# A change to a kernel

A Trainium2 kernel in Tile for eight cores. Each change is traced through the code before it is run; then its result is given, and at the end why.

## The inputs

From the reference program:

~~~python
D_MODEL = 1024
BATCH = 1
SEQ = 1024
DEPTH = 1
MEM_LEN = 256
HEAD_DIM = 64
NSA_HEADS = 16
NSA_KV_GROUPS = 4
NSA_HPG = NSA_HEADS // NSA_KV_GROUPS
CMP_LEN = 32
CMP_STRIDE = 16
CMP_HIDDEN = 256
SEL_BLOCK = 64
SEL_TOPK = 8
WINDOW = 512
Q_BLOCK = 128
ROPE_THETA = 500000.0
ROPE_DIM = HEAD_DIM // 4
RNN_WIDTH = D_MODEL
RNN_BLOCKS = 16
RNN_BLOCK_DIM = RNN_WIDTH // RNN_BLOCKS
CONV_WIDTH = 4
RGLRU_C = 8.0
XATTN_HEADS = 4
XATTN_WIDTH = XATTN_HEADS * HEAD_DIM
D_FF = 4 * D_MODEL
N_BRANCHES = 3
RMS_EPS = 1e-6
NSA_Q = NSA_HEADS * HEAD_DIM
NSA_KV = NSA_KV_GROUPS * HEAD_DIM
NSA_GATES = NSA_HEADS * 3
IN_WIDTHS = (NSA_Q, NSA_KV, NSA_KV, NSA_KV, NSA_KV, NSA_KV, NSA_KV, NSA_GATES,
             RNN_WIDTH, RNN_WIDTH, XATTN_WIDTH, N_BRANCHES * D_MODEL)
D_IN = sum(IN_WIDTHS)
kernel_name = "hybrid_nsa_rglru_gated_block"
~~~

The reference program's inputs, by name, type and shape, before any split over the cores:

~~~text
x: bfloat16 [1, 1024, 1024]
mem: bfloat16 [1, 256, 1024]
g_mix: bfloat16 [1, 1024]
w_in: bfloat16 [1, 1024, 7984]
cmp_pos_k: bfloat16 [1, 32, 64]
cmp_pos_v: bfloat16 [1, 32, 64]
w_cmp_k1: bfloat16 [1, 2048, 256]
w_cmp_k2: bfloat16 [1, 256, 64]
w_cmp_v1: bfloat16 [1, 2048, 256]
w_cmp_v2: bfloat16 [1, 256, 64]
conv_w: bfloat16 [1, 4, 1024]
conv_b: bfloat16 [1, 1024]
w_rg_a: bfloat16 [1, 16, 64, 64]
b_rg_a: bfloat16 [1, 1024]
w_rg_i: bfloat16 [1, 16, 64, 64]
b_rg_i: bfloat16 [1, 1024]
rg_lambda: bfloat16 [1, 1024]
g_mem: bfloat16 [1, 1024]
w_mem_kv: bfloat16 [1, 1024, 512]
w_xo: bfloat16 [1, 256, 1024]
w_o: bfloat16 [1, 1024, 1024]
g_mlp: bfloat16 [1, 1024]
w_up: bfloat16 [1, 1024, 4096]
w_down: bfloat16 [1, 4096, 1024]
g_final: bfloat16 [1024]
~~~

## The kernel

This version passes the check below. Parts that the changes do not touch are left out, as marked.

~~~python
import re
import numpy as np
import ml_dtypes
from concourse import mybir, bass
from concourse.libnrt import PhysicalAddress, get_dma_mask_from_physical, logical_to_physical_core_id
D_MODEL, SEQ, HD = 1024, 1024, 64
BF, F32, F32R = mybir.dt.bfloat16, mybir.dt.float32, mybir.dt.float32r
ACT = mybir.ActivationFunctionType
ALU = mybir.AluOpType
AX = mybir.AxisListType
NEG = -1.0e30
EPS = 1e-6
OFF_KC, OFF_VC, OFF_KS, OFF_VS, OFF_KW, OFF_VW = 1024, 1280, 1536, 1792, 2048, 2304
OFF_G, OFF_XR, OFF_GR, OFF_QX, OFF_M = 2560, 2608, 3632, 4656, 4912
K = 1024
LAG = dict(PE=(197, 0), DVE=(155, 127), ACT=(145, 34), Pool=(90, 105), SP=(190, 190))
BOOST = {"c0": 25100, "c1": 84100, "c2": -2900, "c3": 67800, "cmp": 17500, "gate": -36500, "kq": -9800, "lam": 105300, "rnn": 3200, "s0": 43800, "s1": 47900, "s2": 44500, "s3": 43000, "val": -108900, "w0": 69300, "w1": -5900, "w2": 75400, "w3": 28200, "x": -11400, "xat": 400}
class Tl:
    def __init__(self, make, space, shape, dt, lo, hi, tag):
        self.make, self.space, self.shape, self.dt = make, space, tuple(shape), dt
        self.lo, self.hi, self.tag = lo, hi, tag
        self.real = None
        self.acc = []
        self.left = 0
    def get(self):
        if self.real is None:
            self.real = self.make()
        return self.real
    def __getitem__(self, idx):
        return Lz(self, (), self.shape, None)[idx]
def _span(i, n):
    if isinstance(i, int):
        return (i, i + 1), None
    if isinstance(i, slice) and all(v is None or isinstance(v, int) for v in (i.start, i.stop, i.step)):
        r = range(*i.indices(n))
        return (r[0], r[-1] + 1), len(r)
    return (0, n), i.size
class Lz:
    def __init__(self, tl, ops, shape, box):
        self.tl, self.ops, self.shape, self.box = tl, ops, tuple(shape), box
    def _with(self, op, shape, box=None):
        return Lz(self.tl, self.ops + (op,), shape, box or self.box)
    def __getitem__(self, idx):
        idx = idx if isinstance(idx, tuple) else (idx,)
        if idx == (slice(None),):
            idx = (slice(None),) * len(self.shape)
        idx = idx + (slice(None),) * (len(self.shape) - len(idx))
        sp = [_span(i, n) for i, n in zip(idx, self.shape)]
        box = None if self.box else tuple(a for a, _ in sp)
        return self._with(("i", idx), [n for _, n in sp if n is not None], box)
    def rearrange(self, pat, **kw):
        left, right = [re.findall(r"\([^)]*\)|\S+", t) for t in pat.split("->")]
        size = dict(kw)
        for tok, n in zip(left, self.shape):
            names = tok.strip("()").split()
            known = int(np.prod([size[a] for a in names if a in size]))
            for a in names:
                if a not in size:
                    size[a] = n // known
        shape = [int(np.prod([size[a] for a in tok.strip("()").split()])) for tok in right]
        return self._with(("r", pat, kw), shape)
    def unsqueeze(self, d):
        return self._with(("u", d), self.shape[:d] + (1,) + self.shape[d:])
    def to_broadcast(self, shape):
        return self._with(("b", shape), shape)
    def bitcast(self, dt):
        return self._with(("c", dt), self.shape)
    def get(self):
        v = self.tl.get()
        for op in self.ops:
            if op[0] == "i":
                v = v[op[1]]
            elif op[0] == "r":
                v = v.rearrange(op[1], **op[2])
            elif op[0] == "u":
                v = v.unsqueeze(op[1])
            elif op[0] == "b":
                v = v.to_broadcast(op[1])
            else:
                v = v.bitcast(op[1])
        return v
    @property
    def n(self):
        return int(np.prod(self.shape[1:]))
class Op:
    def __init__(self, eng, calls, cost, deps, prio):
        self.eng, self.calls, self.cost, self.deps, self.prio = eng, calls, cost, deps, prio
        self.tls = {}
class Plan:
    def __init__(self, psum_bufs):
        self.ops = []
        self.eager = False
        self.psum_bufs = psum_bufs
        self.sb = []
        self.boost = 0
        self.cls = "load"
    def engine(self, name, real):
        plan = self
        class E:
            def __getattr__(_, meth):
                return lambda *a, **k: plan.call(name, real, meth, a, k)
        return E()
    @staticmethod
    def cost(name, meth, a, k, out, ins):
# ... lines 105 to 115 left out
        if name == "ACT":
            ap = 210 * isinstance(k.get("scale"), Lz) + 75 * isinstance(k.get("bias"), Lz)
            return 70 + 0.83 * n + (170 if k.get("accum_out") is not None else ap)
        if name == "DVE":
            if meth in ("tensor_copy", "tensor_scalar", "memset"):
# ... lines 121 to 127 left out
            return 70 + 1.06 * per * n
        if k.get("op") == ALU.pow:
            return 300 + 160 * n
        return 100 + n * (2.25 if meth == "tensor_tensor" else 1.0)
    def any(self, engs, meth, out, **k):
        alts = []
        for e in engs:
            if e == "ACT":
                m, kk = ("copy", k) if meth == "tensor_copy" else ("mul", dict(in_=k["in0"], mul=k["scalar1"]))
                alts.append((e, self.real[e], m, (), dict(out=out, **kk)))
            else:
                alts.append((e, self.real[e], meth, (), dict(out=out, **k)))
        self.call(*alts[0], alts=alts)
    def call(self, name, real, meth, a, k, alts=None):
        if self.eager:
            g = lambda v: v.get() if isinstance(v, (Lz, Tl)) else v
            return getattr(real, meth)(*[g(v) for v in a], **{q: g(v) for q, v in k.items()})
        out = k["out"] if "out" in k else a[0]
        args = [v for v in a[(0 if "out" in k else 1):]] + [v for q, v in k.items() if q not in ("out", "accum_out")]
        ins = [v for v in args if isinstance(v, Lz)]
        writes = [v for v in (out, k.get("accum_out")) if isinstance(v, Lz)]
        cost = self.cost(name, meth, a, k, out, ins)
        if name == "PE" and self.cls == "cmp" and out.n == 64:
            cost = 48
        i = len(self.ops)
        if name == "PE" and self.ops:
            last = self.ops[-1]
# ... lines 155 to 157 left out
        for v, w in [(v, False) for v in ins] + [(v, True) for v in writes]:
# ... lines 159 to 162 left out
            if tl.space == "sb" and w:
# ... lines 164 to 166 left out
                for o in tl.over:
                    deps.update(j for j, _, _ in o.acc if j != i)
        if i == len(self.ops):
            op = Op(name, [], 0, set(), 0)
            op.alts = [(al[0], self.cost(al[0], al[2], al[3], al[4], out, ins), al) for al in alts or ()]
            fn = a[2] if meth == "activation" else None
            op.table = {ACT.Exp: 1, ACT.Tanh: 1, ACT.Ln: 2, ACT.Sqrt: 3}.get(fn, 0)
            op.out = out.tl if isinstance(out, Lz) else None
            op.dma = 0
            op.cls = self.cls
            op.boost = self.boost + BOOST.get(self.cls, 0)
            self.ops.append(op)
        op = self.ops[i]
# ... lines 180 to 189 left out
    def flush(self):
        ops = self.ops
        n = len(ops)
        lat = 190
        succ = [[] for _ in range(n)]
# ... lines 195 to 206 left out
        for tl, u in users.values():
            tl.left = len(u)
        engs = ("PE", "DVE", "ACT", "Pool", "SP")
        free = dict.fromkeys(engs, 0.0)
# ... lines 211 to 218 left out
        held = {}
        need = [len(op.deps) for op in ops]
        outer = {}
        for key, (tl, u) in users.items():
# ... lines 223 to 234 left out
        order = []
        while len(order) < n:
            best = None
            for q in engs + ("any",):
                for i in ready[q]:
                    e = q
                    if q == "any":
                        e = min(ops[i].alts, key=lambda al: max(free[al[0]], at[i]) + al[1])[0]
                    t = max(free[e], at[i])
                    ok = True
# ... lines 245 to 250 left out
                    if not ok:
                        continue
                    if e == "SP" and len(dma_done) >= 8:
                        t = max(t, dma_done[-8])
                    c = (t, -ops[i].prio, e, i)
# ... lines 256 to 292 left out
        self.span = max(free[e] for e in engs if e != "SP")
        g = lambda v: v.get() if isinstance(v, (Lz, Tl)) else v
        for i in order:
            for real, meth, a, k in ops[i].calls:
# ... lines 297 to 299 left out
def input_shard_spec():
    ch = (None, ("core_a", "core_b", "hbm"))
    return {
        "conv_w": (None, None, ("core_a", "core_b", "hbm")),
        "conv_b": ch, "b_rg_a": ch, "b_rg_i": ch, "rg_lambda": ch,
        "w_rg_a": (None, ("core_a", "core_b", "hbm"), None, None),
        "w_rg_i": (None, ("core_a", "core_b", "hbm"), None, None),
    }
def make_tables():
    inv = 1.0 / (500000.0 ** (np.arange(0, 16, 2, dtype=np.float32) / np.float32(16)))
    def angles(pos):
        ang = pos.astype(np.float32)[:, None] * inv[None, :].astype(np.float32)
        return np.cos(ang).astype(np.float32), np.sin(ang).astype(np.float32)
    b = lambda a: a.astype(ml_dtypes.bfloat16)
    c, s = angles(np.arange(SEQ))
    rope = np.stack([np.concatenate([c, c], 1).T, np.concatenate([-s, s], 1).T]).astype(np.float32)
# ... lines 316 to 321 left out
    q = np.arange(128)
    cc, cs = angles(np.arange(63) * 16 + 31)
    for h in range(2):
        tf[h, :, 0:128] = np.eye(128)
        tf[h, :63, 128:160] = np.concatenate([cc, cc, -cs, cs], 1)
        tf[h, :, 160:416] = (np.arange(16)[None, :] < np.arange(16)[:, None]).astype(np.float32).reshape(1, 256)
        tb[h, :, 0:256] = np.where(np.arange(256)[None, :] <= h * 128 + q[:, None], 0.0, NEG)
# ... lines 329 to 351 left out
def kernel(tc, ins, outs):
    nc = tc.nc
    GROUPS = [list(range(8))]
    tab = {k: nc.inline_tensor(v, name="tab_" + k) for k, v in make_tables().items()}
    pid = nc.partition_id()
    hf = pid % 2
    grp = pid // 2
    plan = Plan(dict(A=2, X=4))
    V, S, PE = plan.engine("DVE", nc.vector), plan.engine("ACT", nc.scalar), plan.engine("PE", nc.tensor)
    P, SP = plan.engine("Pool", nc.gpsimd), plan.engine("SP", nc.sync)
    plan.real = dict(DVE=nc.vector, ACT=nc.scalar, Pool=nc.gpsimd)
    VP, VA, VAP = ("DVE", "Pool"), ("DVE", "ACT"), ("DVE", "ACT", "Pool")
    def copy_(engs, out, in_):
        plan.any(engs, "tensor_copy", out, in_=in_)
    def tt_(out, in0, in1, op):
        plan.any(VP, "tensor_tensor", out, in0=in0, in1=in1, op=op)
    def ts_(out, in0, s1, s2, op0, op1):
        plan.any(VP, "tensor_scalar", out, in0=in0, scalar1=s1, scalar2=s2, op0=op0, op1=op1)
    def scale_(engs, out, in0, s1):
        plan.any(engs, "tensor_scalar", out, in0=in0, scalar1=s1, scalar2=None, op0=ALU.mult)
    w_in = ins["w_in"][0].rearrange("(k p) f -> p k f", p=128)
    with tc.sbuf_pool(name="big", bufs=1) as big, tc.psum_pool(name="ps", bufs=2) as pp, tc.psum_pool(
            name="p1", bufs=4) as p1:
        def T(off, shape, dt, name):
            n = int(np.prod(shape[1:])) * (2 if dt == BF else 4)
            return Tl(lambda: big.tile(shape, dt, name=name, offset=int(off)), "sb", shape, dt, int(off), int(off) + n, None)
        def ps_tile(pool, tag, dt, shape):
            return Tl(lambda: pool.tile(list(shape), dt, name="ps" + tag, tag=tag), "ps", shape, dt, 0, 0, tag)
        def psA(dt=F32, shape=(128, 1024)):
            return ps_tile(pp, "A", dt, shape)
        def psB(dt=F32, shape=(128, 512)):
            return ps_tile(p1, "X", dt, shape)
        so = [int(186.75 * K)]
        def small(shape, dt, name):
            n = int(np.prod(shape[1:])) * (2 if dt == BF else 4)
            n = (n + 31) // 32 * 32
            t = T(so[0], shape, dt, name)
            so[0] += n
            assert so[0] <= 212480, (name, so[0])
            return t
        def half_tiles(ap):
            return ap.rearrange("p (j h t) -> p j h t", h=2, t=128)[:, :, bass.ds(hf, 1), :].rearrange("p j h t -> p (j h) t")
# ... lines 394 to 401 left out
        def first(i):
            plan.boost = 1e9 - 1e6 * i
        first(0)
        SP.dma_start(out=idb[:], in_=tab["idb"][:, :])
        first(1)
        SP.dma_start(out=xt[0][:], in_=x[0:128, :])
        first(2)
        SP.dma_start(out=gmix[:], in_=ins["g_mix"][0].rearrange("(k p) -> p k", p=128))
# ... lines 410 to 419 left out
        SP.dma_start(out=tf[:], in_=tab["tf"][bass.ds(hf, 1)].rearrange("a p c -> (a p) c"))
        idf, cr = tf[:, 0:128], tf[0:64, 128:160]
        lt = tf[:, 160:416].rearrange("p (a b) -> p a b", a=16)
        CR = T(166.5 * K, [128, 1024], F32, "CR")
        SR = T(170.5 * K, [128, 1024], F32, "SR")
# ... lines 425 to 430 left out
        SP.dma_start(out=rm[:].bitcast(F32), in_=tab["rm"][:, :])
        SP.dma_start(out=wqb[:], in_=w_in[:, :, bass.ds(grp * 256, 256)])
# ... lines 433 to 435 left out
        SP.dma_start(out=prm[:, 0:4], in_=ins["conv_w"][0].rearrange("k c -> c k"))
# ... lines 437 to 442 left out
        SP.dma_start(out=wg[:, :, 0:12], in_=w_in[:, :, bass.ds(grp * 12 + OFF_G, 12)])
        SP.dma_start(out=wg[:, :, 12:268], in_=w_in[:, :, bass.ds(grp * 256 + OFF_M, 256)])
        tb = small([128, 768], BF, "tb")
        SP.dma_start(out=tb[:], in_=tab["tb"][bass.ds(hf, 1)].rearrange("a p c -> (a p) c"))
# ... lines 447 to 453 left out
        for i, o in enumerate((OFF_XR, OFF_GR, OFF_M + 1024)):
            SP.dma_start(out=wrnn[i][:], in_=w_in[:, :, bass.ds(pid * 128 + o, 128)])
        wbd = small([128, 2, 128], BF, "wbd")
        P.memset(wbd[:], 0.0)
# ... lines 458 to 462 left out
        SP.dma_start(out=kts[64:80, :].bitcast(F32), in_=tab["hot"][:, :])
# ... lines 464 to 467 left out
        SP.dma_start(out=gmem[:], in_=ins["g_mem"][0].rearrange("(k p) -> p k", p=128))
        gmlp = small([128, 8], BF, "gmlp")
        SP.dma_start(out=gmlp[:], in_=ins["g_mlp"][0].rearrange("(k p) -> p k", p=128))
# ... lines 471 to 477 left out
        junk = T(176.5 * K, [128, 1024], BF, "junk")
        expo = small([128, 8], F32, "expo")
        P.memset(expo[:], -0.5)
        def rsqrt_mean(out, ss, n):
            V.tensor_scalar(out=ss, in0=ss, scalar1=1.0 / 1024.0, scalar2=EPS, op0=ALU.mult, op1=ALU.add)
            P.tensor_tensor(out=out, in0=ss, in1=expo[:, 0:n], op=ALU.pow)
        rstd = small([128, 8], F32, "rstd")
        onesr = T(126 * K, [128, 128], F32R, "onesr")
# ... lines 486 to 488 left out
        def stats(h):
            r = rstd[:, 4 * h:4 * h + 4]
            rsqrt_mean(r, ssq[:, 4 * h:4 * h + 4], 4)
            V.tensor_tensor(out=diag[:, 4 * h:4 * h + 4, :], in0=idb[:].unsqueeze(1).to_broadcast([128, 4, 128]),
                            in1=r.unsqueeze(2).to_broadcast([128, 4, 128]), op=ALU.mult)
            pr = psB()
            PE.matmul(pr[:], onesr[:], diag[:, 4 * h:4 * h + 4, :], start=True, stop=True)
            copy_(VA, rbc[:, h * 512:(h + 1) * 512], pr[:])
        for t in range(8):
            S.activation(junk[:], xt[t][:], ACT.Square, accum_out=ssq[:, t:t + 1])
            pt = psB(BF, (128, 8, 128))
            for k in range(8):
# ... lines 501 to 511 left out
        SP.dma_start(out=wmem[:], in_=ins["w_mem_kv"][0].rearrange("(k p) f -> p k f", p=128))
        def proj(w, c0, rhs):
            ps = psA()
            for i in range(2):
                for k in range(8):
                    PE.matmul(ps[:, i * 512:(i + 1) * 512], w[:, k, c0:c0 + 128], rhs(k, i), start=(k == 0), stop=(k == 7))
            return ps
        seq = lambda k, i: xg32[:, k, i * 512:(i + 1) * 512]
        tt_(CR[:], CR[:], rbc[:], ALU.mult)
        tt_(SR[:], SR[:], rbc[:], ALU.mult)
# ... lines 522 to 534 left out
        QT = T(154 * K, [128, 4, 512], F32R, "QT")
        hs_ = [slice(0, 512), slice(512, 1024)]
        for i in range(2):
            copy_(VA, kraw[:, hs_[i]], pk[:, hs_[i]])
            tt_(kn[:, hs_[i]], kraw[:, hs_[i]], CR[:, hs_[i]], ALU.mult)
        pq = psA()
        v4 = lambda ap: ap.rearrange("p (j t) -> p j t", j=4)
        for c in range(2):
            for k in range(8):
# ... lines 544 to 561 left out
        SP.dma_start(out=wqx[:], in_=w_in[:, :, OFF_QX:OFF_QX + 256])
        wxo = T(16 * K, [128, 2, 1024], BF, "wxo")
        SP.dma_start(out=wxo[:], in_=ins["w_xo"][0].rearrange("(k p) f -> p k f", p=128))
# ... lines 565 to 577 left out
        S.activation(lam[:, 0:1], prf[:, 7:8], ACT.Abs)
        S.activation(lam[:, 1:2], lam[:, 0:1], ACT.Exp, scale=-1.0)
        S.activation(lam[:, 2:3], lam[:, 1:2], ACT.Ln, bias=1.0)
        V.tensor_scalar(out=lam[:, 3:4], in0=prf[:, 7:8], scalar1=-1.0, scalar2=0.0, op0=ALU.mult, op1=ALU.max)
        V.tensor_tensor(out=lam[:, 2:3], in0=lam[:, 2:3], in1=lam[:, 3:4], op=ALU.add)
        V.tensor_scalar(out=lam[:, 4:5], in0=lam[:, 2:3], scalar1=-4.0, scalar2=None, op0=ALU.mult)
        V.tensor_scalar(out=lam[:, 5:6], in0=lam[:, 2:3], scalar1=4.0, scalar2=None, op0=ALU.mult)
        hb = small([128, 2], F32, "hb")
        V.tensor_scalar(out=hb[:], in0=prf[:, 5:7], scalar1=0.5, scalar2=None, op0=ALU.mult)
        ss2 = small([128, 4], F32, "ss2")
        rs2 = small([128, 2], F32, "rs2")
        gmf = small([128, 8], F32, "gmf")
        V.tensor_copy(gmf[:], gmlp[:])
# ... lines 591 to 596 left out
        def values(half):
            ps = psB(F32, (128, 4, 128))
            for tt in range(4):
                t = half * 4 + tt
                for k in range(8):
                    PE.matmul(ps[:, tt, :], xgb[:, k, t * 128:(t + 1) * 128], wv[:, k, :], start=(k == 0), stop=(k == 7))
            copy_(VA, vv_[:, half * 4:half * 4 + 4, :], ps[:])
# ... lines 604 to 606 left out
        SG = T(162 * K, [128, 4, 268], F32, "SG")
        for j in range(4):
            ps = psB()
            for k in range(8):
                PE.matmul(ps[:, 0:268], half_tiles(xgb[:, k, :])[:, j, :], wg[:, k, :], start=(k == 0), stop=(k == 7))
            S.activation(SG[:, j, :], ps[:, 0:268], ACT.Tanh, scale=0.5)
        ts_(SG[:], SG[:], 0.5, 0.5, ALU.mult, ALU.add)
        kcT = small([64, 64], F32R, "kcT")
        vcb = small([64, 64], BF, "vcb")
        def fill_compress():
# ... lines 617 to 639 left out
            hid = T(126 * K, [128, 2, 2, 66], F32, "hid")
            zz = lambda r, a, st, sp: PE.matmul(a, zr[r, 0:128], zr[r, 0:132].rearrange("p (a b) -> p a b", a=2), start=st, stop=sp)
            for i in (1, 0):
                ph = psB(F32, (128, 2, 66))
                rows = slice(i * 64, (i + 1) * 64)
                zz(rows, ph[:], True, False)
                n = 0
                for l in range(32):
                    for c in range(2):
                        for src in ((khi, klo) if i == 0 else (khi,)):
                            if l < 16:
                                rhs, dst = src[rows, bass.ds(l, 64, step=16)], ph[:, c, 0:64]
                            else:
                                rhs, dst = src[rows, bass.ds(16 + l, 64, step=16)], ph[:, c, 1:65]
                            PE.matmul(dst, w1[rows, l, c * 128:(c + 1) * 128], rhs, start=False, stop=False)
                            n += 1
                            if n in (32, 64, 96):
                                yield 1.0
                zz(rows, ph[:], False, True)
                copy_(VA, hid[:, i], ph[:])
            V.tensor_tensor(out=bia[:], in0=hid[:, :, :, 0], in1=hid[:, :, :, 64], op=ALU.add)
            hh = T(132 * K + 2112, [128, 2, 2, 64], F32, "hh")
# ... lines 662 to 668 left out
            yield 0.5
            S.activation(h2[:], h2[:], ACT.Tanh, scale=0.7978845608028654)
            V.tensor_scalar(out=h2[:], in0=h2[:], scalar1=1.0, scalar2=0.5, op0=ALU.add, op1=ALU.mult)
            hidr = T(94784, [128, 2, 2, 64], F32R, "hidr")
# ... lines 673 to 689 left out
        RF = lambda i, nm: T(64 * K + 4160 * i, [128, 1028], F32, nm)
        RB = lambda i, nm: T(64 * K + 24960 + 2080 * i, [128, 1024], BF, nm)
        def fill_rnn():
            def proj_rnn(i, dst, o=0):
                for hlf in range(2):
                    ps = psB()
                    for k in range(8):
                        PE.matmul(ps[:], wrnn[i][:, k, :], xgb[:, k, hlf * 512:(hlf + 1) * 512], start=(k == 0), stop=(k == 7))
                    if i == 2:
                        S.activation(dst[:, hlf * 512:hlf * 512 + 512], ps[:], ACT.Tanh, scale=0.5)
                    else:
                        copy_(VA, dst[:, o + hlf * 512:o + hlf * 512 + 512], ps[:])
                    yield 1.7
# ... lines 703 to 717 left out
            g2 = RF(5, "g2")
            S.activation(g2[:, 0:1024], gr[:, 0:1024], ACT.Square)
            ts_(g2[:, 0:1024], g2[:, 0:1024], 0.044715, 1.0, ALU.mult, ALU.add)
            tt_(g2[:, 0:1024], g2[:, 0:1024], gr[:, 0:1024], ALU.mult)
            yield 0.6
            S.activation(g2[:, 0:1024], g2[:, 0:1024], ACT.Tanh, scale=0.7978845608028654)
            ggb = T(120 * K, [128, 1024], BF, "ggb")
            ts_(th1b[:, 0:1024], th1b[:, 0:1024], 1.0, 0.25, ALU.add, ALU.mult)
# ... lines 726 to 729 left out
            for i, dst in enumerate((thr, thi)):
                for hlf in range(2):
                    ps = psB()
                    PE.matmul(ps[:], wbd[:, i, :], xcb[:, hlf * 512:(hlf + 1) * 512], start=True, stop=True)
                    S.activation(dst[:, hlf * 512:(hlf + 1) * 512], ps[:], ACT.Tanh, scale=0.5, bias=hb[:, i:i + 1])
                yield 0.8
            aa = RF(4, "aa")
            S.activation(aa[:, 0:1024], thr[:, 0:1024], ACT.Exp, scale=lam[:, 4:5], bias=lam[:, 4:5])
            V.scalar_tensor_tensor(out=xc[:, 0:1024], in0=thi[:, 0:1024], scalar=1.0, in1=xc[:, 0:1024], op0=ALU.add, op1=ALU.mult)
            yield 0.6
            tl = RF(0, "tl")
            S.activation(tl[:, 0:1024], thr[:, 0:1024], ACT.Tanh, scale=lam[:, 5:6], bias=lam[:, 5:6])
            yield 0.6
            m2 = RF(5, "m2")
            S.activation(m2[:, 0:1024], aa[:, 0:1024], ACT.Square)
            V.scalar_tensor_tensor(out=m2[:, 0:1024], in0=m2[:, 0:1024], scalar=1.0, in1=tl[:, 0:1024], op0=ALU.add, op1=ALU.mult)
            yield 0.6
            S.activation(m2[:, 0:1024], m2[:, 0:1024], ACT.Sqrt)
            yield 0.6
            V.scalar_tensor_tensor(out=m2[:, 0:1024], in0=m2[:, 0:1024], scalar=0.5, in1=xc[:, 0:1024], op0=ALU.mult, op1=ALU.mult)
# ... lines 750 to 757 left out
        def fill_x():
            uT = box_["uT"]
            memT = T(178.5 * K, [128, 8, 256], BF, "memT")
            for i in range(2):
                S.activation(T(77 * K, [128, 1024], BF, f"mjunk{i}")[:], memt[i][:], ACT.Square, accum_out=mss[:, i:i + 1])
            rsqrt_mean(mrs[:], mss[:], 2)
            yield 0.3
# ... lines 765 to 800 left out
            HORD = (0, 2, 1, 3)
            pxs = T(29 * K, [128, 4, 256], BF, "pxs")
            for hp in range(2):
# ... lines 804 to 809 left out
                for i in range(2):
                    ii = 2 * hp + i
                    S.activation(pxs[:, ii, :], px[:, i, :], ACT.Exp, bias=xm[:, ii:ii + 1], accum_out=xs[:, ii:ii + 1])
                yield 0.8
            V.reciprocal(xs[:], xs[:])
            th2 = T(20 * K, [128, 8, 128], BF, "th2")
            for g in range(2):
                pg = psB(F32, (128, 4, 128))
                for c in range(4):
                    for k in range(8):
                        PE.matmul(pg[:, c, :], wm2[:, k, (4 * g + c) * 128:(4 * g + c + 1) * 128], uT[:, k, :], start=(k == 0), stop=(k == 7))
                S.activation(th2[:, 4 * g:4 * g + 4, :], pg[:], ACT.Tanh, scale=0.5)
                yield 1.7
            ts_(th2[:], th2[:], 0.5, 0.5, ALU.mult, ALU.add)
# ... lines 824 to 829 left out
            yield 0.7
            po = psB()
            ox = T(31 * K, [128, 4, 64], BF, "ox")
            for i, hx in enumerate(HORD):
                for m in range(2):
                    PE.matmul(po[:, i * 64:(i + 1) * 64], pxT[:, i * 2 + m, :], vx[:, m, hx * 64:(hx + 1) * 64],
                              start=(m == 0), stop=(m == 1))
            V.tensor_tensor(out=ox[:].rearrange("p (a b) c -> p b a c", a=2), in0=po[:, 0:256].rearrange("p (b a c) -> p b a c", a=2, b=2),
                            in1=xs[:].rearrange("p (b a) -> p b a", a=2).unsqueeze(3).to_broadcast([128, 2, 2, 64]), op=ALU.mult)
            yield 0.5
# ... lines 840 to 854 left out
        box_ = {}
        own = pid * 128
        ysn = T(178.5 * K, [128, 4, 2, 256], BF, "ysn")
        Pb = [T((166.5 + 2 * i) * K, [128, 1024], BF, f"pb{i}") for i in range(3)]
        PTb = [T((172.5 + 2 * i) * K, [128, 8, 128], BF, f"ptb{i}") for i in range(3)]
        two = lambda shape, dt, name: [small(shape, dt, name + str(i)) for i in range(2)]
        ec = small([128, 4, 64], F32, "ec")
        pcb = small([128, 4, 64], BF, "pcb")
# ... lines 863 to 874 left out
        def qtile(j, h, kr):
            return QT[0:kr, h, j * 128:(j + 1) * 128]
        def branch(j, win):
# ... lines 878 to 880 left out
            keys = nk * 128
            key_at = (lambda c, n: bass.ds(hf * 128 + (kt0 * 128 + c), n)) if w5 else (lambda c, n: slice(c, c + n))
            val_at = (lambda p: bass.ds(hf + (kt0 + p), 1)) if w5 else (lambda p: slice(p, p + 1))
            hpt = max(1, 1024 // keys) if keys in (256, 512) else 1
            KT, kr = (ktw, 64) if win else (kts, 80 if j >= 2 else 64)
            st = sts[cnt["b"] % 4]
            cnt["b"] += 1
            if w5:
                parts = [(0, 320, 0, [(0, tb[:, 384:512])]), (320, 320, 512, [(192, tb[:, 256:384])])]
            else:
                parts = [(c, min(512, keys - c), c, [(keys - 256 - c, tb[:, 0:256])] if c + 512 >= keys else [])
                         for c in range(0, keys, 512)]
            def scores(ps):
                if w5:
                    return ps[:].rearrange("p (a b) -> p a b", a=2)[:, :, 0:320]
                return ps[:, 0:hpt * keys].rearrange("p (a b) -> p a b", a=hpt)
            box = {}
            units = []
            for h0 in range(0, 4, hpt):
# ... lines 900 to 903 left out
                def s_stage(h0=h0, pb=pb, d=d):
                    ps = d["ps"] = psA()
                    for hi in range(hpt):
                        base = hi * keys
                        for c, n, at, mk in parts:
                            PE.matmul(ps[:, base + at:base + at + n], qtile(j, h0 + hi, kr), KT[0:kr, key_at(c, n)],
                                      start=True, stop=not mk)
# ... lines 911 to 917 left out
                def e_stage(h0=h0, pb=pb, d=d):
                    ps = d["ps"]
                    for hi in range(hpt):
                        o, v = pb[:, hi * keys:(hi + 1) * keys], ps[:, hi * keys:(hi + 1) * keys]
                        if w5:
                            o, v = o.rearrange("p (a b) -> p a b", a=2), scores(ps)
                        S.activation(o, v, ACT.Exp,
                                     bias=st[:, h0 + hi:h0 + hi + 1], accum_out=st[:, 4 + h0 + hi:5 + h0 + hi])
                    if win and j < 2:
                        S.activation(st[:, 8 + h0:8 + h0 + hpt], st[:, 12 + h0:12 + h0 + hpt], ACT.Exp)
                def t_stage(h0=h0, pb=pb, ptb=ptb, u=u):
                    n = hpt * nk
                    pt = psB(BF, (128, 8, 128))
                    for i in range(n):
                        PE.transpose(pt[:, i, :], pb[:, i * 128:(i + 1) * 128], idb[:])
                    copy_(VA, ptb[:, 0:n, :], pt[:, 0:n, :])
                def v_stage(h0=h0, ptb=ptb):
                    if h0 == 0:
                        box["po"] = psB(F32, (128, 4, 64))
                    po = box["po"]
                    vo = 64 if win else 0
                    for hi in range(hpt):
                        for p in range(nk):
                            PE.matmul(po[:, h0 + hi, :], ptb[:, hi * nk + p, :], vv_[:, val_at(p), vo:vo + 64].rearrange("p a c -> p (a c)"), start=(p == 0),
                                      stop=(p == nk - 1))
                def c_stage(h0=h0):
                    if h0 + hpt == 4:
                        po = box["po"]
                        sums = st[:, 4:8]
                        if win and j < 2:
                            V.scalar_tensor_tensor(out=sums, in0=st[:, 8:12], scalar=tf[:, 481 + 2 * j:482 + 2 * j], in1=sums,
                                                   op0=ALU.mult, op1=ALU.add)
                        V.tensor_scalar(out=sums, in0=sums, scalar1=1e-30, scalar2=None, op0=ALU.max)
                        V.reciprocal(sums, sums)
                        V.tensor_tensor(out=sums, in0=sums, in1=SG[:, j, bass.ds(2 if win else 1, 4, step=3)], op=ALU.mult)
                        first = win and j < 3
                        if first:
                            to = accs[j]
                        else:
                            to = tmpo[j % 2]
                        V.tensor_tensor(out=to[:], in0=po[:], in1=sums.unsqueeze(2).to_broadcast([128, 4, 64]), op=ALU.mult)
                        if not first:
                            tt_(accs[j][:], accs[j][:], to[:], ALU.add)
                units.append([("w" if win else "s") + str(j), s_stage, e_stage, t_stage, v_stage, c_stage])
            return units
        def compressed(j):
            st = cst[j % 2]
            sb = sbs[j % 2]
            d = {}
            def s_stage():
                ps = d["ps"] = psB(F32, (128, 4, 64))
                PE.matmul(ps[:], idb[:], tb[:, 512 + j * 64:576 + j * 64].unsqueeze(1).to_broadcast([128, 4, 64]), start=True,
                          stop=False)
                for hd in range(4):
                    PE.matmul(ps[:, hd, :], qtile(j, hd, 64), kcT[:, :], start=False, stop=(hd == 3))
                V.tensor_reduce(out=st[:, 0:4], in_=ps[:], axis=AX.X, op=ALU.max, negate=True)
                if j == 0:
                    V.tensor_scalar(out=st[:, 0:4], in0=st[:, 0:4], scalar1=1e20, scalar2=None, op0=ALU.min)
            def e_stage():
                ps = d["ps"]
                for hd in range(4):
                    S.activation(ec[:, hd, :], ps[:, hd, :], ACT.Exp, bias=st[:, hd:hd + 1])
                V.scalar_tensor_tensor(out=ec[:], in0=ec[:], scalar=1.17549435e-38, in1=ec[:], op0=ALU.is_ge, op1=ALU.mult)
                V.tensor_reduce(out=st[:, 4:8], in_=ec[:], axis=AX.X, op=ALU.add)
                V.tensor_scalar(out=st[:, 4:8], in0=st[:, 4:8], scalar1=1e-30, scalar2=None, op0=ALU.max)
                V.reciprocal(st[:, 4:8], st[:, 4:8])
                V.tensor_tensor(out=ec[:], in0=ec[:], in1=st[:, 4:8].unsqueeze(2).to_broadcast([128, 4, 64]), op=ALU.mult)
                V.tensor_copy(pcb[:], ec[:])
                if j >= 2:
                    V.tensor_reduce(out=imp[:], in_=ec[:].rearrange("p a b -> p b a"), axis=AX.X, op=ALU.add)
                    V.tensor_reduce(out=vv[:], in_=imp[:].rearrange("p (a b) -> p a b", b=4), axis=AX.X, op=ALU.add)
                    V.scalar_tensor_tensor(out=vv[:], in0=imp[:, bass.ds(3, 16, step=4)], scalar=-0.5, in1=vv[:], op0=ALU.mult,
                                           op1=ALU.add)
                    V.scalar_tensor_tensor(out=vv[:, 1:16], in0=imp[:, bass.ds(3, 15, step=4)], scalar=0.5, in1=vv[:, 1:16],
                                           op0=ALU.mult, op1=ALU.add)
                    o = 416 + (j - 2) * 32
                    V.tensor_tensor(out=vv[:], in0=vv[:], in1=tf[:, o:o + 16], op=ALU.mult)
                    V.tensor_tensor(out=vv[:], in0=vv[:], in1=tf[:, o + 16:o + 32], op=ALU.add)
                    o_ = vv[:].unsqueeze(1).to_broadcast([128, 16, 16])
                    s_ = vv[:].unsqueeze(2).to_broadcast([128, 16, 16])
                    V.tensor_tensor(out=gt[:], in0=o_, in1=s_, op=ALU.is_gt)
                    V.tensor_tensor(out=eq[:], in0=o_, in1=s_, op=ALU.is_equal)
                    V.tensor_tensor(out=eq[:], in0=eq[:], in1=lt, op=ALU.mult)
                    V.tensor_tensor(out=gt[:], in0=gt[:], in1=eq[:], op=ALU.add)
                    V.tensor_reduce(out=sb[:], in_=gt[:], axis=AX.X, op=ALU.add)
                    V.tensor_scalar(out=sb[:], in0=sb[:], scalar1=7.5, scalar2=NEG, op0=ALU.is_ge, op1=ALU.mult)
            def t_stage():
                pT = psB(BF, (128, 512))
                for hd in range(4):
                    PE.transpose(pT[0:64, hd * 128:(hd + 1) * 128], pcb[:, hd, :], idb[:])
                copy_(VA, pcT[:], pT[0:64, :])
            def sel_stage():
                if j >= 2:
                    pT = psB()
                    PE.transpose(pT[0:16, 0:128], sb[:], idf)
                    V.tensor_copy(QT[64:80, :, j * 128:(j + 1) * 128], pT[0:16, 0:128].unsqueeze(1).to_broadcast([16, 4, 128]))
            def v_stage():
                po = psB(F32, (128, 4, 64))
                for hd in range(4):
                    PE.matmul(po[:, hd, :], pcT[:, hd * 128:(hd + 1) * 128], vcb[:], start=True, stop=True)
                to = tmpo[j % 2] if j < 3 else accs[3]
                V.tensor_tensor(out=to[:], in0=po[:],
                                in1=SG[:, j, bass.ds(0, 4, step=3)].unsqueeze(2).to_broadcast([128, 4, 64]), op=ALU.mult)
                if j < 3:
                    tt_(accs[j][:], accs[j][:], to[:], ALU.add)
            return [["c" + str(j), s_stage, e_stage, t_stage, v_stage, sel_stage]]
        def finish(j):
            def f():
                tt_(yb[:], accs[j][:].rearrange("p a b -> p (a b)"), SG[:, j, 12:268], ALU.mult)
                pT = psB(BF, (128, 2, 128))
                for c in range(2):
                    PE.transpose(pT[:, c, :], yb[:, c * 128:(c + 1) * 128], idb[:])
                V.tensor_copy(ysn[:, j], pT[:].rearrange("p a b -> p (a b)").unsqueeze(1).to_broadcast([128, 2, 256]))
            return f
        units = []
        for j in range(4):
            units += branch(j, True)
        nwin = len(units)
        sel = [branch(j, False) for j in range(4)]
        win = units
        sel[2][0].append(finish(0))
        sel[2][1].append(finish(1))
        sel[2][3].append(finish(2))
        sel[3][3].append(finish(3))
        w3 = win[7:11]
        units = (win[:7] + sel[0] + sel[1] + compressed(2) + w3[:1] + compressed(3) + w3[1:2] + compressed(0) + w3[2:3]
                 + compressed(1) + w3[3:] + sel[2] + sel[3])
        for nm, f in (("cmp", fill_compress), ("xat", fill_x), ("rnn", fill_rnn)):
            plan.cls = nm
            for _ in f():
                pass
        for u in units:
            for f in u:
                if isinstance(f, str):
                    plan.cls = f
                else:
                    f()
        plan.cls = "end"
        ysr, ygx = box_["ysr"], box_["ygx"]
        wup = ins["w_up"][0].rearrange("(k p) f -> p k f", p=128)
        wdn = ins["w_down"][0].rearrange("(f p) d -> p f d", p=128)
        wo = T(128 * K, [128, 8, 1024], BF, "wo")
        wu = [T(a * K, [128, 4096], BF, f"wu{k}") for k, a in enumerate((0, 8, 94, 102, 32, 40, 48, 56))]
        wd = [T(a * K, [128, 4, 1024], BF, f"wd{f}") for f, a in enumerate((64, 72, 80, 110, 118, 16, 24, 128))]
        for k in (0, 1, 2, 3, 4, 5):
            SP.dma_start(out=wu[k][:], in_=wup[:, k, :])
        for k in range(0, 8, 4):
            SP.dma_start(out=wo[:, k:k + 4, :], in_=ins["w_o"][0].rearrange("(k p) f -> p k f", p=128)[:, k:k + 4, :])
        xo = small([128, 1024], BF, "xo")
        SP.dma_start(out=xo[:], in_=x[bass.ds(own, 128), :])
        ET = mybir.EngineType
        manual = tc.manual_schedule(engines={ET.PE, ET.DVE, ET.Activation, ET.Pool, ET.SP})
        manual.__enter__()
        plan.flush()
        print("SPAN", plan.span)
        rcr = T(170.5 * K, [128, 8, 128], BF, "rcr")
        rcn = T(172.5 * K, [128, 8, 256], BF, "rcn")
        with tc.collective(replica_groups=GROUPS, shared_outs=[rcr[:].get(), rcn[:].get()], sems=2) as co:
            a, b = co.sems
            n1 = co.remote_dma_broadcast_einops(rcr[:].get(), ysr[:].rearrange("p (s c) -> p s c", s=8).get(), remote_sem=a,
                                                rearrange="R p S c -> S p R c")
            n2 = co.remote_dma_broadcast_einops(rcn[:].get(), ysn[:].rearrange("p j e c -> p (j e) c").get(), remote_sem=b,
                                                rearrange="R p S c -> S p R c")
            co.wait_inc(a, n1, acquire=[rcr[:].get()])
            co.wait_inc(b, n2, acquire=[rcn[:].get()])
        gfb = T(156 * K, [128, 1024], BF, "gfb")
        warm = psB()
        for _ in range(10):
            PE.matmul(warm[:], idb[:], tb[:, 0:512], start=True, stop=True)
        yT = T(144 * K, [128, 4, 2, 128], BF, "yT")
        ya = T(158 * K, [128, 4, 2, 128], BF, "ya")
        arrived = T(48 * K, [128, 8], BF, "arrived")
        V.tensor_copy(arrived[:], rcr[:, 0, 0:8])
        for k in (6, 7):
            SP.dma_start(out=wu[k][:], in_=wup[:, k, :])
        SP.dma_start(out=gfb[:], in_=ins["g_final"][:].unsqueeze(0).to_broadcast([128, 1024]))
        V.tensor_tensor(out=ya[:].rearrange("p a b c -> p (a b) c"), in0=rcr[:], in1=ygx[:], op=ALU.add)
        rcv = rcn[:].rearrange("p (g e) (b c) -> p g e b c", e=2, b=2)
        for g in (0, 2):
            V.tensor_tensor(out=yT[:, g:g + 2], in0=rcv[:, g:g + 2, bass.ds(hf, 1)].rearrange("p g e b c -> p g (e b) c"),
                            in1=ya[:, g:g + 2], op=ALU.add)
        ph = psA()
        hres = T(148 * K, [128, 1024], F32, "hres")
        hbf = T(152 * K, [128, 1024], BF, "hbf")
        vT = T(154 * K, [128, 8, 128], BF, "vT")
        for i in range(2):
            cs = slice(i * 512, (i + 1) * 512)
            for k in range(8):
                PE.matmul(ph[:, cs], yT[:, k // 2, k % 2, :], wo[:, k, cs], start=(k == 0), stop=(k == 7))
            V.tensor_tensor(out=hbf[:, cs], in0=ph[:, cs], in1=xo[:, cs], op=ALU.add)
        for i in range(2):
            pT = psB(BF, (128, 4, 128))
            for k in range(4):
                PE.transpose(pT[:, k, :], hbf[:, (4 * i + k) * 128:(4 * i + k + 1) * 128], idb[:])
            nv = 4 if i == 0 else 2
            V.tensor_tensor(out=vT[:, 4 * i:4 * i + nv, :], in0=pT[:, 0:nv, :],
                            in1=gmlp[:, 4 * i:4 * i + nv].unsqueeze(2).to_broadcast([128, nv, 128]), op=ALU.mult)
            for k in range(nv, 4):
                S.activation(vT[:, 4 * i + k, :], pT[:, k, :], ACT.Copy, scale=gmf[:, 4 * i + k:4 * i + k + 1])
        for f in range(8):
            SP.dma_start(out=wd[f][:], in_=wdn[:, 4 * f:4 * f + 4, :])
        hT = T(162 * K, [128, 32, 128], BF, "hT")
        rls = [T(160 * K + K * i, [128, 4, 128], BF, f"rl{i}") for i in range(2)]
        def up(fg):
            ps = psB(F32, (128, 4, 128))
            for i in range(4):
                f = fg * 4 + i
                for k in range(8):
                    PE.matmul(ps[:, i, :], wu[k][:, f * 128:(f + 1) * 128], vT[:, k, :], start=(k == 0), stop=(k == 7))
            rl = rls[fg % 2]
            S.activation(rl[:], ps[:], ACT.Relu)
            V.tensor_tensor(out=hT[:, fg * 4:fg * 4 + 4, :], in0=rl[:], in1=rl[:], op=ALU.mult)
        up(0)
        for i in range(2):
            cs = slice(i * 512, (i + 1) * 512)
            V.tensor_tensor(out=hres[:, cs], in0=ph[:, cs], in1=xo[:, cs], op=ALU.add)
        hg = T(182.75 * K, [128, 1024], F32, "hg")
        S.activation(hg[:], hres[:], ACT.Square, scale=1.0 / 32.0, accum_out=ss2[:, 0:1])
        V.tensor_scalar(out=ss2[:, 0:1], in0=ss2[:, 0:1], scalar1=EPS, scalar2=None, op0=ALU.add)
        V.reciprocal(rs2[:, 0:1], ss2[:, 0:1])
        for fg in range(1, 8):
            up(fg)
        oall = T(0, [128, 8, 1024], BF, "oall")
        P.memset(oall[:], 0.0)
        gather = tc.collective(replica_groups=GROUPS, shared_outs=[oall[:].get()], sems=1)
        co = gather.__enter__()
        (a,) = co.sems
        pd = psA()
        CH = (0, 512, 896, 1024)
        for c in range(3):
            cs = slice(CH[c], CH[c + 1])
            for f in range(32):
                PE.matmul(pd[:, cs], hT[:, f, :], wd[f // 4][:, f % 4, cs], start=(f == 0), stop=(f == 31))
            V.scalar_tensor_tensor(out=hres[:, cs], in0=pd[:, cs], scalar=rs2[:, 0:1], in1=hres[:, cs], op0=ALU.mult, op1=ALU.add)
            S.activation(hbf[:, cs], hres[:, cs], ACT.Square, scale=1.0 / 32.0, accum_out=ss2[:, 1 + c:2 + c])
            (V if c == 2 else P).tensor_tensor(out=hg[:, cs], in0=hres[:, cs], in1=gfb[:, cs], op=ALU.mult)
            if c == 1:
                V.scalar_tensor_tensor(out=ss2[:, 1:2], in0=ss2[:, 1:2], scalar=EPS, in1=ss2[:, 2:3], op0=ALU.add, op1=ALU.add)
        V.tensor_scalar(out=ss2[:, 3:4], in0=ss2[:, 3:4], scalar1=ss2[:, 1:2], scalar2=None, op0=ALU.add)
        P.tensor_tensor(out=rs2[:, 1:2], in0=ss2[:, 3:4], in1=expo[:, 0:1], op=ALU.pow)
        ob = T(158 * K, [128, 1024], BF, "ob")
        V.tensor_scalar(out=ob[:, 0:640], in0=hg[:, 0:640], scalar1=rs2[:, 1:2], scalar2=None, op0=ALU.mult)
        S.activation(ob[:, 640:1024], hg[:, 640:1024], ACT.Copy, scale=rs2[:, 1:2])
        SP.dma_start(out=outs[0][0][0:128, :], in_=ob[:])
        for arm in tc.SwitchCoreId([ET.Pool], n=128):
            rank = arm.logical % 8
            core = lambda r: logical_to_physical_core_id(arm.logical - rank + r, arm.node_id_4)
            if rank:
                pa = PhysicalAddress.from_phys(core(0), node_id=arm.node_id_4)
                co.remote_dma(oall[:, rank, :].get(), ob[:].get(), remote_sem=a, pid=pa.pnc, routing_id=pa.rid,
                              dma_engine_mask=get_dma_mask_from_physical(arm.pa.phys, core(0)))
            else:
                co.wait_entry_barrier(synchronizes=[oall[:].get()])
                total = sum(bin(get_dma_mask_from_physical(core(r), core(0))).count("1") for r in range(1, 8))
                co.wait_inc(a, total, acquire=[oall[:].get()])
        gather.__exit__(None, None, None)
        manual.__exit__(None, None, None)
        SP.dma_start(out=outs[0][0][128:1024, :].rearrange("(t p) d -> p t d", p=128), in_=oall[:, 1:8, :])
~~~

## The check

Each version is built for the chip and then run in the instruction-level simulator with its race detector on. The run must end, and the outputs must be finite and agree with the reference within bounds. A version can fail by a data race, a semaphore race, a deadlock, NaN or inf, wrong values, a read of memory that it has not written, or a refusal by the build. The simulator fills memory that was never written with NaN and refuses most reads of bytes that still belong to an earlier tile. Tile gives a tile its slot at its first write; tiles of one tag take their slots in the order in which the code first writes them, while other ready work may be reordered; a deadlock over slots is found when the kernel is built.

## Change 1, to the kernel above

~~~diff
--- before.py
+++ after.py
@@ -1096,15 +1096,15 @@
         for g in (0, 2):
             V.tensor_tensor(out=yT[:, g:g + 2], in0=rcv[:, g:g + 2, bass.ds(hf, 1)].rearrange("p g e b c -> p g (e b) c"),
                             in1=ya[:, g:g + 2], op=ALU.add)
-        ph = psA()
+        phs = [psB(), psB()]
         hres = T(148 * K, [128, 1024], F32, "hres")
         hbf = T(152 * K, [128, 1024], BF, "hbf")
         vT = T(154 * K, [128, 8, 128], BF, "vT")
         for i in range(2):
             cs = slice(i * 512, (i + 1) * 512)
             for k in range(8):
-                PE.matmul(ph[:, cs], yT[:, k // 2, k % 2, :], wo[:, k, cs], start=(k == 0), stop=(k == 7))
-            V.tensor_tensor(out=hbf[:, cs], in0=ph[:, cs], in1=xo[:, cs], op=ALU.add)
+                PE.matmul(phs[i][:], yT[:, k // 2, k % 2, :], wo[:, k, cs], start=(k == 0), stop=(k == 7))
+            V.tensor_tensor(out=hbf[:, cs], in0=phs[i][:], in1=xo[:, cs], op=ALU.add)
         for i in range(2):
             pT = psB(BF, (128, 4, 128))
             for k in range(4):
@@ -1130,46 +1130,61 @@
         up(0)
         for i in range(2):
             cs = slice(i * 512, (i + 1) * 512)
-            V.tensor_tensor(out=hres[:, cs], in0=ph[:, cs], in1=xo[:, cs], op=ALU.add)
-        hg = T(182.75 * K, [128, 1024], F32, "hg")
-        S.activation(hg[:], hres[:], ACT.Square, scale=1.0 / 32.0, accum_out=ss2[:, 0:1])
+            V.tensor_tensor(out=hres[:, cs], in0=phs[i][:], in1=xo[:, cs], op=ALU.add)
+        S.activation(hbf[:], hres[:], ACT.Square, scale=1.0 / 32.0, accum_out=ss2[:, 0:1])
         V.tensor_scalar(out=ss2[:, 0:1], in0=ss2[:, 0:1], scalar1=EPS, scalar2=None, op0=ALU.add)
         V.reciprocal(rs2[:, 0:1], ss2[:, 0:1])
         for fg in range(1, 8):
             up(fg)
-        oall = T(0, [128, 8, 1024], BF, "oall")
-        P.memset(oall[:], 0.0)
+        oall = T(0, [128, 7, 1026], BF, "oall")
+        P.memset(oall[:], 1.0)
         gather = tc.collective(replica_groups=GROUPS, shared_outs=[oall[:].get()], sems=1)
         co = gather.__enter__()
         (a,) = co.sems
-        pd = psA()
         CH = (0, 512, 896, 1024)
+        hg = T(182.75 * K, [128, 1026], BF, "hg")
+        own_ss = hg[:, 1024:1026].bitcast(F32)
+        rt = small([128, 8], F32, "rt")
+        S.activation(rt[:, 0:1], rs2[:, 0:1], ACT.Sqrt)
         for c in range(3):
             cs = slice(CH[c], CH[c + 1])
+            pd = (psB, psB, psA)[c]()
+            po = pd[:, 0:CH[c + 1] - CH[c]]
             for f in range(32):
-                PE.matmul(pd[:, cs], hT[:, f, :], wd[f // 4][:, f % 4, cs], start=(f == 0), stop=(f == 31))
-            V.scalar_tensor_tensor(out=hres[:, cs], in0=pd[:, cs], scalar=rs2[:, 0:1], in1=hres[:, cs], op0=ALU.mult, op1=ALU.add)
+                PE.matmul(po, hT[:, f, :], wd[f // 4][:, f % 4, cs], start=(f == 0), stop=(f == 31))
+            V.scalar_tensor_tensor(out=hres[:, cs], in0=po, scalar=rs2[:, 0:1], in1=hres[:, cs], op0=ALU.mult, op1=ALU.add)
             S.activation(hbf[:, cs], hres[:, cs], ACT.Square, scale=1.0 / 32.0, accum_out=ss2[:, 1 + c:2 + c])
-            (V if c == 2 else P).tensor_tensor(out=hg[:, cs], in0=hres[:, cs], in1=gfb[:, cs], op=ALU.mult)
+            V.tensor_tensor(out=hg[:, cs], in0=hres[:, cs], in1=gfb[:, cs], op=ALU.mult)
             if c == 1:
                 V.scalar_tensor_tensor(out=ss2[:, 1:2], in0=ss2[:, 1:2], scalar=EPS, in1=ss2[:, 2:3], op0=ALU.add, op1=ALU.add)
-        V.tensor_scalar(out=ss2[:, 3:4], in0=ss2[:, 3:4], scalar1=ss2[:, 1:2], scalar2=None, op0=ALU.add)
-        P.tensor_tensor(out=rs2[:, 1:2], in0=ss2[:, 3:4], in1=expo[:, 0:1], op=ALU.pow)
-        ob = T(158 * K, [128, 1024], BF, "ob")
-        V.tensor_scalar(out=ob[:, 0:640], in0=hg[:, 0:640], scalar1=rs2[:, 1:2], scalar2=None, op0=ALU.mult)
-        S.activation(ob[:, 640:1024], hg[:, 640:1024], ACT.Copy, scale=rs2[:, 1:2])
-        SP.dma_start(out=outs[0][0][0:128, :], in_=ob[:])
+        V.tensor_scalar(out=own_ss, in0=ss2[:, 3:4], scalar1=ss2[:, 1:2], scalar2=None, op0=ALU.add)
+        parts = ((0, 512), (512, 896), (896, 1026))
         for arm in tc.SwitchCoreId([ET.Pool], n=128):
             rank = arm.logical % 8
             core = lambda r: logical_to_physical_core_id(arm.logical - rank + r, arm.node_id_4)
+            mask = lambda r: get_dma_mask_from_physical(core(r), core(0))
             if rank:
                 pa = PhysicalAddress.from_phys(core(0), node_id=arm.node_id_4)
-                co.remote_dma(oall[:, rank, :].get(), ob[:].get(), remote_sem=a, pid=pa.pnc, routing_id=pa.rid,
-                              dma_engine_mask=get_dma_mask_from_physical(arm.pa.phys, core(0)))
+                for c0, c1 in parts:
+                    co.remote_dma(oall[:, rank - 1, c0:c1].get(), hg[:, c0:c1].get(), remote_sem=a, pid=pa.pnc,
+                                  routing_id=pa.rid, dma_engine_mask=mask(rank))
             else:
                 co.wait_entry_barrier(synchronizes=[oall[:].get()])
-                total = sum(bin(get_dma_mask_from_physical(core(r), core(0))).count("1") for r in range(1, 8))
-                co.wait_inc(a, total, acquire=[oall[:].get()])
+                co.wait_inc(a, len(parts) * sum(bin(mask(r)).count("1") for r in range(1, 8)), acquire=[oall[:].get()])
         gather.__exit__(None, None, None)
+        ob = T(158 * K, [128, 1024], BF, "ob")
+        S.activation(rt[:, 0:1], own_ss, ACT.Sqrt)
+        V.reciprocal(rt[:, 0:1], rt[:, 0:1])
+        V.tensor_scalar(out=ob[:], in0=hg[:, 0:1024], scalar1=rt[:, 0:1], scalar2=None, op0=ALU.mult)
+        rows = outs[0][0].rearrange("(t p) d -> p t d", p=128)
+        SP.dma_start(out=rows[:, 0], in_=ob[:])
+        S.activation(rt[:, 1:8], oall[:, :, 1024:1026].bitcast(F32).rearrange("p a b -> p (a b)"), ACT.Sqrt)
+        V.reciprocal(rt[:, 1:8], rt[:, 1:8])
+        oscl = [T((16 + 2 * r) * K, [128, 1024], BF, f"oscl{r}") for r in range(7)]
+        for r in range(7):
+            if r in (2, 5):
+                S.activation(oscl[r][:], oall[:, r, 0:1024], ACT.Copy, scale=rt[:, r + 1:r + 2])
+            else:
+                V.tensor_scalar(out=oscl[r][:], in0=oall[:, r, 0:1024], scalar1=rt[:, r + 1:r + 2], scalar2=None, op0=ALU.mult)
+            SP.dma_start(out=rows[:, r + 1], in_=oscl[r][:])
         manual.__exit__(None, None, None)
-        SP.dma_start(out=outs[0][0][128:1024, :].rearrange("(t p) d -> p t d", p=128), in_=oall[:, 1:8, :])
~~~

### Trace

1. The hunks in order.
   - `ph = psA()` becomes `phs = [psB(), psB()]`: two tag-X tiles, one bank each. Writers and both readers use `phs[i][:]`.
   - The 1/rms-squared statistic sends its square to `hbf` (152K) instead of `hg`.
   - `oall` goes from `[128, 8, 1024]` to `[128, 7, 1026]` BF at offset 0, and its memset from 0.0 to 1.0.
   - `hg` becomes BF `[128, 1026]` at 182.75K, with `own_ss` a F32 view of its last two columns. New `rt`, and an early Sqrt.
   - `pd` becomes one tile per chunk: X, X, A.
   - `hg` is multiplied on DVE only; the `pow`, the early `ob` and its store go.
   - Each sender issues three remote DMAs from `hg` to row `rank - 1`; the wait total is tripled.
   - After the gather: `ob`, `rt[:, 1:8]`, seven `oscl` tiles and eight stores, all inside the manual schedule.

2. X slots, four of them. First-write order is warm, phs0, phs1, pT0, pT1, then the `up(0)` tile. Warm is finished when its matmuls are, so pT1 can take its slot. Live at `up(0)`: phs0 and phs1 (read again by the `hres` adds after `up(0)`), and possibly pT0 and pT1. Does `up(0)` need a phs slot? Under strict rotation it would be handed phs0's, whose release is a DVE add behind `hT` in DVE order, and `hT` needs `up(0)`: a cycle.

3. Is it rotation or any free slot? Code in the untouched part decides. `sel[2][3].append` means branch 2 has four units, hence `hpt` 1. Its `po` is first written in unit 0 and read in unit 3's `c_stage`. After it X is written by t1, `finish(1)`, t2, t3. t3 is the fourth tile after `po`; rotation would give it `po`'s slot, whose release needs t3. That kernel builds, so a freed slot is taken whichever it is. `up(0)` then takes pT0's slot after the four-column `vT` product, an earlier DVE instruction with no dependence on `up(0)`. From `up(1)` on, phs are gone too. No cycle.

4. Bank conflicts. phs0 and phs1 are separate banks, so PE on phs1 beside DVE on phs0 touches different banks; the Trainium skill's PSUM page puts the collision at bank and quadrant. Each chunk's `pd` is its own tile: widths 512, 384, 128, all within one bank (the third is the first 128 columns of an A tile). Each accumulation runs start at f=0 to stop at f=31, alone in its bank. This removes the old sharing of a bank between chunks 1 and 2.

5. `hbf` as scratch for Square: its earlier readers are the PE transposes; the ACT write is a tracked write-after-read. Later chunk squares write it on the same engine. Nobody reads it as data again.

6. Space. `oall` is 7·1026·2 = 14364 bytes, inside wu0 and wu1 (0 to 16K), whose last reader is `up(7)`; the memset is a tracked overlap. `oscl` r sits at 16K+2r K, 16K to 30K, over wd5 and wd6, last read in chunk 2 before the gather's data exists. `hg` runs 187136 to 189188, under 191232 where the small tiles start. `ob` at 158K overlies `ya`, long read. `rt` grows the small area by 32 bytes; the total cannot be formed.

7. The F32 views. `own_ss` starts at 187136+2048 = 189184, a multiple of 4. Row r's tail in `oall` is at 2052r+2048: 2048, 8204 for r=3, 14360 for r=6, all multiples of 4. Does the Lz shape (left at 2 by `bitcast`) matter? In eager mode only `get()` runs, and replays index, bitcast, rearrange on the real access pattern: `[128, 7, 1]` with step 513 words, merged to seven columns, which match `rt[:, 1:8]`. Merging a unit dimension is representable as one step; the builder's code for it is not printed, a small residual risk.

8. Are all `hg` bytes written before sending? Chunks write 0:512, 512:896, 896:1024 and `own_ss` writes 1024:1026. The three parts cover 0:512, 512:896, 896:1026, each reading only such bytes. Nothing later writes `hg`; `ob` only reads it, so a send in flight cannot be overwritten.

9. The statistic. Squares carry scale 1/32, so the sums are means. `ss2[:,1]` takes EPS and `ss2[:,2]`; `own_ss` adds `ss2[:,3]`. Sqrt then reciprocal equals the former power -0.5. `rt[:, 0:1]` is first the early Sqrt's scratch from `rs2[:, 0:1]` (written by the reciprocal, positive), then overwritten by ACT. Square and Copy are filler functions beside the Sqrt set. An extra bf16 rounding of `hg` costs about 2^-9 relative, the size of the output's own.

10. Semaphore counts. One DMA per rank formerly contributed popcount(mask); three contribute three times, and `mask(r)` on rank 0 equals the sender's `mask(rank)` since `core(rank)` is the arm's own core. The Trainium skill's DMA page warns that an intermediate value on a shared semaphore says nothing about which bytes landed. Rank 0 waits once, for the full 3·sum, so every increment must have arrived.

11. Rows: rank 1 goes to row 0 and rank 7 to row 6; reading, row r goes to `rows[:, r + 1]` with `rt[:, r + 1]`. r=0 is rank 1, r=3 rank 4, r=6 rank 7. `rows[:, 0]` is the core's own. The eight stores hit disjoint DRAM rows.

12. Does memset race with an arriving write? The memset precedes the collective, whose entry barrier names `oall`; senders target rank 0's rows only behind it. Readers on ACT and DVE follow `acquire=[oall]` and the exit. On other cores `oall` is never received: the tail is 0x3F803F80, about 1.002, so Sqrt and reciprocal stay finite. The new fill of 1.0 is what keeps those cores from an inf.

13. Engine legality and queues. The `hg` product moves from Pool to DVE, reading SBUF; no Pool instruction touches PSUM. Scale pointers are F32 `[128, 1]`. Stores wait on the `oscl` writers. Nothing in the Pool arms waits on work that comes after the gather, so no cycle arises.

14. Weighing. No fault was found. The riskiest change is the two phs tiles held across `up(0)` in a four-slot tag, closed by pT0's earlier release and the free-slot behaviour shown in step 3; next the strided F32 view of `oall`, aligned by step 7. The forecast is that the version passes, with residual doubt on the bitcast and rearrange in the builder.

Verdict before the run: it passes the check (chance of passing: 79 in 100).

### Result

The version produced NaN or inf.

~~~text
concourse.bass_interp.WorkerFailure: Worker process crashed during simulation: 3 (exit code 1), 6 (exit code 1), 7 (exit code 1), 8 (exit code 1)
Worker 3 raised bass_rust.NonfiniteError: hg_2309 has 1 nan elements, 0.006009615384615385%
(The other workers' errors are in this exception's `raised`, and on stderr.)
~~~

## Trying a fix

The message names `hg` and 1 NaN, at 0.006009615384615385%, which is 1 in 16640 elements. 16640 is 128 times 130, the width of the part (896, 1026), so the count fits the BF source of that `remote_dma`. `own_ss = hg[:, 1024:1026].bitcast(F32)` made two of those columns the halves of one float. Column 1024 holds its low mantissa bits. Read as BF, they are NaN or inf where the eight exponent bits are all ones, about 1 value in 256, and there are 128 per core. The statistic itself is finite; step 7 checked only alignment and shape. Every BF column sent has to be a number. Sending F32 views would also hide the halves, but would give the collective views of another dtype. Storing the float as a BF value plus a BF remainder keeps the transfers unchanged; the receiver adds the two.

~~~diff
--- before.py
+++ after.py
@@ -1144,5 +1144,4 @@
         CH = (0, 512, 896, 1024)
         hg = T(182.75 * K, [128, 1026], BF, "hg")
-        own_ss = hg[:, 1024:1026].bitcast(F32)
         rt = small([128, 8], F32, "rt")
         S.activation(rt[:, 0:1], rs2[:, 0:1], ACT.Sqrt)
@@ -1158,5 +1157,7 @@
             if c == 1:
                 V.scalar_tensor_tensor(out=ss2[:, 1:2], in0=ss2[:, 1:2], scalar=EPS, in1=ss2[:, 2:3], op0=ALU.add, op1=ALU.add)
-        V.tensor_scalar(out=own_ss, in0=ss2[:, 3:4], scalar1=ss2[:, 1:2], scalar2=None, op0=ALU.add)
+        V.tensor_scalar(out=ss2[:, 3:4], in0=ss2[:, 3:4], scalar1=ss2[:, 1:2], scalar2=None, op0=ALU.add)
+        V.tensor_copy(hg[:, 1024:1025], ss2[:, 3:4])
+        V.scalar_tensor_tensor(out=hg[:, 1025:1026], in0=hg[:, 1024:1025], scalar=-1.0, in1=ss2[:, 3:4], op0=ALU.mult, op1=ALU.add)
         parts = ((0, 512), (512, 896), (896, 1026))
         for arm in tc.SwitchCoreId([ET.Pool], n=128):
@@ -1174,10 +1175,11 @@
         gather.__exit__(None, None, None)
         ob = T(158 * K, [128, 1024], BF, "ob")
-        S.activation(rt[:, 0:1], own_ss, ACT.Sqrt)
+        S.activation(rt[:, 0:1], ss2[:, 3:4], ACT.Sqrt)
         V.reciprocal(rt[:, 0:1], rt[:, 0:1])
         V.tensor_scalar(out=ob[:], in0=hg[:, 0:1024], scalar1=rt[:, 0:1], scalar2=None, op0=ALU.mult)
         rows = outs[0][0].rearrange("(t p) d -> p t d", p=128)
         SP.dma_start(out=rows[:, 0], in_=ob[:])
-        S.activation(rt[:, 1:8], oall[:, :, 1024:1026].bitcast(F32).rearrange("p a b -> p (a b)"), ACT.Sqrt)
+        V.tensor_tensor(out=rt[:, 1:8], in0=oall[:, :, 1024], in1=oall[:, :, 1025], op=ALU.add)
+        S.activation(rt[:, 1:8], rt[:, 1:8], ACT.Sqrt)
         V.reciprocal(rt[:, 1:8], rt[:, 1:8])
         oscl = [T((16 + 2 * r) * K, [128, 1024], BF, f"oscl{r}") for r in range(7)]
~~~

Both tail columns now hold finite BF numbers: the rounded statistic and its small remainder. Their sum keeps about 16 bits, far finer than the BF output. Space, rows, parts and semaphore counts stay as they were. On cores that receive nothing the fill of 1.0 gives a sum of 2.0, so the root stays finite. The remaining risk is a later fault in the collective or the stores that the early stop hid. Chance of passing: 85 in 100.

The patched version passed the check.

The run confirms that the failing element came from the float32 halves in `hg`, and no later fault appeared; the patched version was not run on a chip. The patch cures the failure that the check reports: both tail columns now hold BF values. It gives up exact float32 statistics in the gathered rows, and adds a copy and a subtraction before the sends and an addition after the gather. No other printed BF transfer carries float32 bits.

## Why change 1 failed

The deciding rule is the check's: the source of a remote DMA is tested for finiteness in the dtype of the view through which the DMA reads it, here BF since `hg[:, c0:c1]` takes no `bitcast`, whatever its bytes are later read as. It rests on the message and on the run that passed. The float32 sums themselves were finite. In this gather the kernel before the change sent only `ob`, all genuine bf16 values.

On a chip a same-dtype DMA copies bytes without a cast (the Trainium skill, DMA page) and ACT reads them as F32, so only the checker objects.

The trace in hindsight. Step 8 quoted the failing part, "896:1026", and asked only whether its bytes were written before the send and left alone after it. Step 7 checked the F32 views for alignment and shape. Neither asked as which dtype the DMA reads `own_ss`. Step 12 applied a bit pattern to the fill, 0x3F803F80, but not to the sums themselves.

Step 10 is loosely worded: `wait_inc` executes no wait here; it declares a count for which later accesses to `oall` wait. The total itself, three times the mask sum, stands. Step 13 says the product moves from Pool to DVE; that holds for chunks 0 and 1, since chunk 2 was already on `V`. Step 3's list leaves out `finish(0)`, which is appended to unit 0 after `v_stage`, so in traced order the fourth X tile after `po` is t2's and not t3's; and `plan.flush()` issues the calls in its own `order`, so the list does not prove how slots are chosen. The conclusion that there is no slot cycle is borne out by the patched version, which keeps `phs`.

To carry over. When float32 bits are packed into the tail of a bf16 tile, check every access that covers the tail without a `bitcast`, a DMA source included: a finiteness check in the tile's dtype can find NaN in the low halves.
